# A change to a kernel

A Trainium2 kernel in Tile. Each change is traced through the code before it is run; then its result is given, and at the end why.

## The inputs

From the reference program:

~~~python
D_MODEL = 1024
BATCH = 1
SEQ = 1024
DEPTH = 2
DEC_BATCH = 8
DEC_SEQ = 1
PAST_LEN = 8192
PAGE_SIZE = 128
N_EVEN = (DEPTH + 1) // 2
N_ODD = DEPTH // 2
EPS = 1e-6
A_WIDTH = D_MODEL
A_HEAD_DIM = 64
A_HEADS = A_WIDTH // A_HEAD_DIM
A_GROUPS = 2
A_STATE = 128
A_CONV = 4
A_CONV_DIM = A_WIDTH + 2 * A_GROUPS * A_STATE
SSD_CHUNK = 128
B_WIDTH = D_MODEL
B_CHUNK = 128
B_GROUPS = B_WIDTH // 128
C_WIDTH = D_MODEL
C_CONV = 31
D_WIDTH = D_MODEL
D_HEADS = 16
D_BLOCK = D_WIDTH // D_HEADS
D_CONV = 4
LRU_C = 8.0
EVEN_IN = 2 * A_WIDTH + 2 * A_GROUPS * A_STATE + A_HEADS + 3 * B_WIDTH
EVEN_MIX = A_WIDTH + B_WIDTH
EVEN_SPLITS = [A_WIDTH, A_WIDTH + A_CONV_DIM, A_WIDTH + A_CONV_DIM + A_HEADS,
               A_WIDTH + A_CONV_DIM + A_HEADS + B_WIDTH,
               A_WIDTH + A_CONV_DIM + A_HEADS + 2 * B_WIDTH]
ODD_IN = 3 * C_WIDTH + 2 * D_WIDTH
ODD_MIX = C_WIDTH + D_WIDTH
ODD_SPLITS = [C_WIDTH, 2 * C_WIDTH, 3 * C_WIDTH, 3 * C_WIDTH + D_WIDTH]
~~~

The reference program's inputs, by name, type and shape:

~~~text
x_prompt: float32 [1, 1024, 1024]
x_sample: float32 [8, 1, 1024]
state_ssm: float32 [1, 8, 16, 64, 128]
state_ssd_conv: float32 [1, 8, 3, 1536]
state_ccv: float32 [1, 8, 30, 1024]
state_lru_conv: float32 [1, 8, 3, 1024]
state_lru: float32 [1, 8, 1024]
norm_even: float32 [1, 1024]
w_in_even: float32 [1, 1024, 5648]
ssd_conv_w: float32 [1, 4, 1536]
ssd_conv_b: float32 [1, 1536]
ssd_dt_bias: float32 [1, 16]
ssd_a_log: float32 [1, 16]
ssd_d: float32 [1, 16]
ssd_norm: float32 [1, 1024]
gmlp_ln_g: float32 [1, 1024]
gmlp_ln_b: float32 [1, 1024]
gmlp_w_s: float32 [1, 8, 128, 128]
gmlp_b_s: float32 [1, 8, 128]
w_out_even: float32 [1, 2048, 1024]
norm_odd: float32 [1, 1024]
w_in_odd: float32 [1, 1024, 5120]
ccv_w: float32 [1, 31, 1024]
ccv_b: float32 [1, 1024]
ccv_ln_g: float32 [1, 1024]
ccv_ln_b: float32 [1, 1024]
lru_conv_w: float32 [1, 4, 1024]
lru_conv_b: float32 [1, 1024]
lru_wa: float32 [1, 16, 64, 64]
lru_ba: float32 [1, 1024]
lru_wx: float32 [1, 16, 64, 64]
lru_bx: float32 [1, 1024]
lru_lambda: float32 [1, 1024]
w_out_odd: float32 [1, 2048, 1024]
final_norm: float32 [1024]
~~~

## The kernel

This version passes the check below.

~~~python
from contextlib import ExitStack
import concourse.bass as bass
import concourse.tile as tile
from concourse import mybir
from concourse._compat import with_exitstack
from concourse.masks import make_identity
F32 = mybir.dt.float32
F32R = mybir.dt.float32r
AF = mybir.ActivationFunctionType
OP = mybir.AluOpType
P = 128
L = 1024
NS = 8
NT = L + NS
CH = NT // 3
NB = 8
NC = 8
EPS = 1e-6
WPRI = 700
NTAG = {"xy": 8, "bc": 4, "S": 1, "xx": 2, "ce": 1, "cb": 2, "ld": 2, "ws": 2, "mt": 4}
RELU_ACT = 4
TPRI = 60
CPRI = 4000
LPRI = 200
PROW = {}
_r = 0
for _n, _k in (("ssd_norm", 1), ("gmlp_ln_g", 1), ("gmlp_ln_b", 1), ("norm_odd", 1), ("ccv_w", 31), ("ccv_b", 1),
               ("ccv_ln_g", 1), ("ccv_ln_b", 1), ("lru_conv_w", 4), ("lru_conv_b", 1), ("lru_ba", 1), ("lru_bx", 1),
               ("lru_lambda", 1), ("ssd_d", 1), ("ssd_a_log", 1), ("ssd_conv_w", 4), ("ssd_conv_b", 1)):
    PROW[_n] = _r
    _r += _k
PR_ALL = _r
PROW["bc_w"] = _r
PROW["bc_b"] = _r + 4
PR_BC = _r + 5
S_SSD, S_LRUC, S_LRU, S_BC = 0, 24, 48, 56
SR_ALL, SR_BC = 56, 80
@with_exitstack
def tile_trunk(ctx, tc, a, o):
    nc = tc.nc
    V, S, T, G, SY = nc.vector, nc.scalar, nc.tensor, nc.gpsimd, nc.sync
    cp = ctx.enter_context(tc.tile_pool(name="cp", bufs=1))
    wp = ctx.enter_context(tc.tile_pool(name="wp", bufs=2))
    hp = ctx.enter_context(tc.tile_pool(name="hp", bufs=1))
    sp = ctx.enter_context(tc.tile_pool(name="sp", bufs=2))
    pp = ctx.enter_context(tc.tile_pool(name="pp", bufs=1, space=bass.MemoryType.PSUM))
    dp = ctx.enter_context(tc.tile_pool(name="dp", bufs=1, space=bass.MemoryType.DRAM))
    def blk(tag, name, shape=None, dt=F32):
        return hp.tile(shape or [P, NT], dt, name=name, tag=tag, bufs=NTAG[tag])
    def bank(tag, name):
        return pp.tile([P, 512], F32, name=name, tag=tag, bufs=4 if tag == "mm" else 2)
    def dram(name, shape):
        return dp.tile(shape, F32, name=name, tag=name, bufs=1)
    def rowt(name):
        return sp.tile([38, P], F32, name=name, tag="rows", bufs=2)
    def rowb(src, off, n, parts=P):
        return bass.AP(tensor=src.tensor, offset=src.offset + off, ap=[[0, parts], [1, n]])
    def tok(c):
        return (P, c * P) if c < 8 else (NS, L)
    ident = cp.tile([P, P], F32, name="ident")
    make_identity(nc, ident)
    tri = cp.tile([P, P], F32, name="tri")
    one1 = cp.tile([P, 1], F32, name="one1")
    V.memset(one1, 1.0)
    ones = one1.to_broadcast([P, P])
    one1r = cp.tile([P, 1], F32R, name="one1r")
    V.tensor_copy(one1r, one1)
    onesr = one1r.to_broadcast([P, P])
    V.memset(tri, 1.0)
    G.affine_select(out=tri, in_=tri, pattern=[[1, P]], compare_op=OP.is_ge, fill=0.0, base=0, channel_multiplier=-1)
    epsc = cp.tile([P, 1], F32, name="epsc")
    V.memset(epsc, EPS)
    S.activation(sp.tile([P, 1], F32, name="pre", tag="xst"), epsc, AF.Sqrt)
    hnh = cp.tile([P, NB, NT], F32R, name="hnh")
    hnl = cp.tile([P, NB, NT], F32R, name="hnl")
    hn = [(hnh[:, k, :], hnl[:, k, :]) for k in range(NB)]
    def load_w(src, name, tags=None, pri=WPRI):
        with tc.high_priority(pri):
            raw = wp.tile([P, NB, P], F32, name="wr_" + name, tag="wr")
            SY.dma_start(raw, src.rearrange("(k p) c -> p k c", p=P))
            if tags is None:
                wh = wp.tile([P, NB, P], F32R, name="wh_" + name, tag="wh")
                wl = wp.tile([P, NB, P], F32R, name="wl_" + name, tag="wl")
            else:
                wh = blk(tags[0], "wh_" + name, [P, NB, P], F32R)
                wl = blk(tags[1], "wl_" + name, [P, NB, P], F32R)
            S.copy(wh, raw)
            V.tensor_sub(wl, raw, wh.bitcast(F32))
        return wh, wl
    def chunk(w, xs, c, name, evac, k0=0):
        wh, wl = w
        ps = bank("mm", f"mm_{name}_{c if isinstance(c, int) else c[0]}")
        cs = slice(c * CH, (c + 1) * CH) if isinstance(c, int) else slice(*c)
        out = ps[:, :cs.stop - cs.start]
        for i in range(NB):
            k = (i + k0) % NB
            xh, xl = xs[k]
            T.matmul(out, wh[:, k, :], xh[:, cs], start=i == 0, stop=False)
            T.matmul(out, wh[:, k, :], xl[:, cs], start=False, stop=False)
            T.matmul(out, wl[:, k, :], xh[:, cs], start=False, stop=i == NB - 1)
        evac(out, cs)
    def unit(src, xs, name, evac, k0=0):
        w = load_w(src, name)
        for c in range(3):
            chunk(w, xs, c, name, evac, k0)
    def split(src, h, l):
        S.copy(h, src)
        V.tensor_sub(l, src, h.bitcast(F32))
    def act_evac(dst, func, **kw):
        def f(ps, cs):
            S.activation(dst[:, cs], ps, func, **kw)
        return f
    def copy_evac(dst):
        def f(ps, cs):
            S.copy(dst[:, cs], ps)
        return f
    def windows(lo, width):
        out = []
        for w in range(0, width, P):
            m = min(P, width - w)
            out.append((lo + w + m - P, P - m, w))
        return out
    def rstd_bcast(R, s, n, lo, width, name):
        win = windows(lo, width)
        ps = bank("sA", "nst_" + name)
        for i, (w0, _, _) in enumerate(win):
            T.matmul(ps[:, i:i + 1], s[:, w0:w0 + P], one1, start=True, stop=True)
        st = sp.tile([P, 9], F32, name="st_" + name, tag="nst")[:, :len(win)]
        S.activation(st, ps[:, :len(win)], AF.Sqrt, bias=epsc, scale=1.0 / n)
        V.reciprocal(st, st)
        for q in range(0, len(win), 4):
            ps = bank("sA", f"nb_{name}{q}")
            end = 0
            for i in range(q, min(len(win), q + 4)):
                _, i0, w = win[i]
                end = w + P - i0
                T.matmul(ps[:, w - q * P:end - q * P], st[:, i:i + 1].to_broadcast([P, P]), ident[:, i0:], start=True, stop=True)
            S.copy(R[:, lo + q * P:lo + end], ps[:, :end - q * P])
        return R
    def ones_sum(src, width, name, tags):
        h, l = (blk(t, f"s{i}_" + name, [P, width], F32R) for i, t in zip("hl", tags))
        split(src, h, l)
        out = []
        for q in range(0, width, CH):
            ps = bank("sA", f"sum_{name}{q}")[:, :CH]
            T.matmul(ps, onesr, h[:, q:q + CH], start=True, stop=False)
            T.matmul(ps, onesr, l[:, q:q + CH], start=False, stop=True)
            out.append((slice(q, q + CH), ps))
        return out
    def rstd_wide(R, s, n, name, tags):
        for cs, ps in ones_sum(s, NT, name, tags):
            S.activation(R[:, cs], ps, AF.Sqrt, bias=epsc, scale=1.0 / n)
            V.reciprocal(R[:, cs], R[:, cs])
        return R
    x_p, x_s = a["x_prompt"][0], a["x_sample"].rearrange("b t d -> (b t) d")
    w_in_e, w_out_e = a["w_in_even"][0], a["w_out_even"][0]
    w_in_o, w_out_o = a["w_in_odd"][0], a["w_out_odd"][0]
    ZC, XC, DTC, UC, VC, GC = 0, 1024, 2560, 2576, 3600, 4624
    GAC, GBC, GCC, XDC, GDC = 0, 1024, 2048, 3072, 4096
    xts, ws = [], []
    for c in range(9):
        n = P if c < 8 else NS
        xt = blk("xy" if c < 8 else "ws", f"xt{c}", [P, L])
        SY.dma_start(xt[:n], x_p[c * P:(c + 1) * P] if c < 8 else x_s)
        xts.append(xt)
        if c == 0:
            gb = blk("ws", "gb", [P, L])
            SY.dma_start(gb, rowb(a["norm_even"], 0, L))
        if c in (2, 3):
            col = XC + 1024 + (c - 2) * 256
            ws.append(load_w(w_in_e[:, col:col + P], "BC"[c - 2] + "0", None, 0))
    rws = [blk("cb", "rw_B0"), blk("cb", "rw_C0")]
    def bc_chunk(c):
        for i in range(2):
            chunk(ws[i], hn, c, "BC"[i] + "0", copy_evac(rws[i]))
    def x_norm(c):
        n = P if c < 8 else NS
        xt = xts[c]
        xn = blk("mt", f"xn{c}", [P, L])
        st = sp.tile([P, 1], F32, name=f"xst{c}", tag="xst")
        S.activation(xn[:n], xt[:n], AF.Square, accum_out=st[:n])
        S.activation(st[:n], st[:n], AF.Sqrt, bias=epsc[:n], scale=1.0 / L)
        V.reciprocal(st[:n], st[:n])
        V.scalar_tensor_tensor(xn[:n], xt[:n], st[:n], gb[:n], op0=OP.mult, op1=OP.mult)
        for q in range(2):
            ps = bank(("sA", "sB")[q], f"xnT{c}{q}")
            for i in range(4):
                j = q * 4 + i
                T.transpose(ps[:, i * P:i * P + n], xn[:n, j * P:(j + 1) * P], ident[:n, :n])
            src = ps.rearrange("p (i t) -> p i t", i=4)[:, :, :n]
            dh = hnh[:, q * 4:q * 4 + 4, c * P:c * P + n]
            S.copy(dh, src)
            V.tensor_sub(hnl[:, q * 4:q * 4 + 4, c * P:c * P + n], src, dh.bitcast(F32))
    res0 = dram("res0", [NB, P, NT])
    def keep_x(cs):
        for c in cs:
            n = P if c < 8 else NS
            xo = blk("ld", f"xo{c}", [P, NB, P])
            for q in range(2):
                ps = bank("mm" if c == 0 else "sB", f"xT{c}{q}")
                for i in range(4):
                    j = q * 4 + i
                    T.transpose(ps[:, i * P:i * P + n], xts[c][:n, j * P:(j + 1) * P], ident[:n, :n])
                S.copy(xo[:, q * 4:q * 4 + 4, :n], ps.rearrange("p (i t) -> p i t", i=4)[:, :, :n])
            SY.dma_start(res0[:, :, c * P:c * P + n].rearrange("j p t -> p j t"), xo[:, :, :n])
    for c in range(9):
        x_norm(c)
        if c == 0:
            keep_x((0,))
    pc = cp.tile([P, NB, PR_BC], F32, name="pc")
    sc = cp.tile([P, NB, SR_BC], F32, name="sc")
    def pcol(name, j, k=0):
        return pc[:, j, PROW[name] + k:PROW[name] + k + 1]
    def load_params():
        pr = blk("bc", "pr", [P, L])
        hrow = sp.tile([2, 16], F32, name="hrow", bufs=1)
        SY.dma_start(hrow[0:1], a["ssd_d"])
        SY.dma_start(hrow[1:2], a["ssd_a_log"])
        for name, r in PROW.items():
            if name in ("bc_w", "bc_b", "ssd_d", "ssd_a_log"):
                continue
            src = a[name]
            if name == "ssd_conv_w":
                SY.dma_start(pr[r:r + 4], src[0, :, :L])
                SY.dma_start(pr[PROW["bc_w"]:PROW["bc_w"] + 4, :512], src[0, :, L:])
            elif name == "ssd_conv_b":
                SY.dma_start(pr[r:r + 1], src[:, :L])
                SY.dma_start(pr[PROW["bc_b"]:PROW["bc_b"] + 1, :512], src[:, L:])
            elif len(src.shape) == 3:
                SY.dma_start(pr[r:r + src.shape[1]], src[0])
            else:
                SY.dma_start(pr[r:r + 1], src)
        hexp = blk("bc", "hexp", [2, 16, 64])
        V.tensor_copy(hexp, hrow[:, :, None].to_broadcast([2, 16, 64]))
        SY.dma_start(pr[PROW["ssd_d"]:PROW["ssd_d"] + 2], hexp.rearrange("p h e -> p (h e)"))
        sr = blk("bc", "sr", [P, L])
        ssc = a["state_ssd_conv"][0].rearrange("b k c -> (b k) c")
        SY.dma_start(sr[S_SSD:S_SSD + 24], ssc[:, :L])
        SY.dma_start(sr[S_LRUC:S_LRUC + 24], a["state_lru_conv"][0].rearrange("b k c -> (b k) c"))
        SY.dma_start(sr[S_LRU:S_LRU + 8], a["state_lru"][0])
        SY.dma_start(sr[S_BC:S_BC + 24, :512], ssc[:, L:])
        for t, dst, rb, ra in ((pr, pc, PR_BC, PR_ALL), (sr, sc, SR_BC, SR_ALL)):
            for q in range(2):
                R = rb if q == 0 else ra
                ps = bank("sA", f"pct{rb}{q}")
                for i in range(4):
                    j = q * 4 + i
                    T.transpose(ps[:, i * P:i * P + R], t[:R, j * P:(j + 1) * P], ident[:R, :R])
                V.tensor_copy(dst[:, q * 4:q * 4 + 4, :R], ps.rearrange("p (i t) -> p i t", i=4)[:, :, :R])
    def tail_rows(t, lo, n, name, *outs):
        ps = bank("sA", "tl_" + name)
        T.transpose(ps[:n, :P], t[:, lo:lo + n], ident)
        rows = rowt("rows_" + name)
        S.copy(rows[:n], ps[:n, :P])
        i = 0
        for dst in outs:
            m = dst.shape[0]
            SY.dma_start(dst, rows[i:i + m])
            i += m
    def conv4(rw, dst, w, bcol, srow, j):
        pw, pb = PROW[w], PROW[bcol]
        col = lambda k: pc[:, j, pw + k:pw + k + 1]
        S.activation(dst, rw, AF.Identity, bias=pc[:, j, pb:pb + 1], scale=col(3))
        st = sc[:, j, srow:srow + 24].rearrange("p (b k) -> p k b", k=3)
        for k in range(3):
            V.scalar_tensor_tensor(dst[:, L:], st[:, k, :], col(k), dst[:, L:], op0=OP.mult, op1=OP.add)
        for k in range(3):
            d = 3 - k
            V.scalar_tensor_tensor(dst[:, d:L], rw[:, :L - d], col(k), dst[:, d:L], op0=OP.mult, op1=OP.add)
    def x_post(rw, col, j, bc, dst, name):
        conv4(rw, dst, "bc_w" if bc else "ssd_conv_w", "bc_b" if bc else "ssd_conv_b", S_BC if bc else S_SSD, j)
        S.activation(dst, dst, AF.Silu)
        tail_rows(rw, L - 3, 11, name, o["ssd_conv_prompt"][0, 0, :, col:col + P], o["ssd_conv_sample"][0, :, 2, col:col + P])
    def x_unit(col, j, bc, dst, name):
        rw = blk("mt", f"rw_{name}")
        unit(w_in_e[:, XC + col:XC + col + P], hn, name, copy_evac(rw))
        x_post(rw, col, j, bc, dst, name)
    Bm, Cm, xy = [None, None], [None, None], [None] * 8
    bcs = dram("bcs", [4, NS, P])
    def b_unit(g):
        Bm[g] = blk("bc", f"B{g}")
        x_unit(1024 + g * P, g, True, Bm[g], f"B{g}")
    def c_unit(g):
        Cm[g] = blk("bc", f"C{g}")
        x_unit(1280 + g * P, 2 + g, True, Cm[g], f"C{g}")
    def bc_rows(g):
        ps = bank("sA", f"bcs{g}")
        T.transpose(ps[:NS, :P], Bm[g][:, L:], ident)
        T.transpose(ps[:NS, P:2 * P], Cm[g][:, L:], ident)
        for i in range(2):
            t = rowt(f"bcr{g}{i}")
            S.copy(t[:NS], ps[:NS, i * P:(i + 1) * P])
            SY.dma_start(bcs[2 * g + i], t[:NS])
    def xj(j):
        xy[j] = blk("xy", f"x{j}")
        x_unit(j * P, j, False, xy[j], f"x{j}")
    load_params()
    Bm[0], Cm[0] = blk("bc", "B0"), blk("bc", "C0")
    for c in range(3):
        bc_chunk(c)
    x_post(rws[0], 1024, 0, True, Bm[0], "B0")
    x_post(rws[1], 1280, 2, True, Cm[0], "C0")
    dt = cp.tile([P, 144], F32, name="dt")
    dA = cp.tile([P, 128], F32, name="dA")
    csv = cp.tile([P, 128], F32, name="csv")
    dec = cp.tile([P, 128], F32, name="dec")
    dtot = cp.tile([P, 128], F32, name="dtot")
    sel = cp.tile([32, 16], F32, name="sel")
    dtb = cp.tile([P, 16], F32, name="dtb")
    ea = cp.tile([P, 16], F32, name="ea")
    csd = dram("csd", [8, 16, P])
    def softplus(dst, t, n, name):
        tm = blk("ld", "spt_" + name, [P, 4, n])
        e, s, s2, p = (tm[:, i, :] for i in range(4))
        V.scalar_tensor_tensor(e, t, -1.0, t, op0=OP.mult, op1=OP.max)
        S.activation(e, e, AF.Exp, scale=-1.0)
        V.tensor_scalar(s, e, 2.0, None, op0=OP.add)
        V.reciprocal(s, s)
        V.tensor_mul(s, s, e)
        V.tensor_mul(s2, s, s)
        V.tensor_scalar(p, s2, 1.0 / 15.0, None, op0=OP.mult)
        for q in (13.0, 11.0, 9.0, 7.0, 5.0, 3.0):
            V.scalar_tensor_tensor(p, p, 1.0 / q, s2, op0=OP.add, op1=OP.mult)
        V.scalar_tensor_tensor(p, p, 1.0, s, op0=OP.add, op1=OP.mult)
        V.tensor_scalar(e, t, 0.0, None, op0=OP.max)
        V.scalar_tensor_tensor(dst, p, 2.0, e, op0=OP.mult, op1=OP.add)
    def dt_unit():
        draw = blk("mt", "draw", [32, NT])
        with tc.high_priority(WPRI):
            raw = wp.tile([P, NB, 16], F32, name="wr_dt", tag="wr")
            SY.dma_start(raw, w_in_e[:, DTC:DTC + 16].rearrange("(k p) c -> p k c", p=P))
            whl = wp.tile([P, NB, 32], F32R, name="wh_dt", tag="wh")
            S.copy(whl[:, :, :16], raw)
            V.tensor_sub(whl[:, :, 16:], raw, whl[:, :, :16].bitcast(F32))
        for c in range(3):
            ps = bank("mm", f"mm_dt{c}")
            cs = slice(c * CH, (c + 1) * CH)
            for k, (xh, xl) in enumerate(hn):
                T.matmul(ps[:32, :CH], whl[:, k, :], xh[:, cs], start=k == 0, stop=False)
                T.matmul(ps[:16, :CH], whl[:, k, :16], xl[:, cs], start=False, stop=k == NB - 1)
            S.copy(draw[:, cs], ps[:32, :CH])
        V.tensor_add(sel, ident[:32, :16], ident[:32, 16:32])
        SY.dma_start(dtb, rowb(a["ssd_dt_bias"], 0, 16))
        ear = blk("mt", "ear", [P, 16])
        SY.dma_start(ear, rowb(a["ssd_a_log"], 0, 16))
        S.activation(ea, ear, AF.Exp)
        ps = bank("sA", "dtT")
        T.matmul(ps[:, 128:144], draw[:, :P], sel, start=True, stop=True)
        for c in range(9):
            n, lo = tok(c)
            T.matmul(ps[:n, c * 16:(c + 1) * 16], draw[:, lo:lo + n], sel, start=True, stop=True)
        dtr = blk("ld", "dtr", [P, 144])
        V.tensor_add(dtr.rearrange("p (c h) -> p c h", h=16), ps[:, :144].rearrange("p (c h) -> p c h", h=16),
                     dtb[:, None, :].to_broadcast([P, 9, 16]))
        softplus(dt, dtr, 144, "dt")
        V.scalar_tensor_tensor(dA.rearrange("p (c h) -> p c h", h=16), dt[:, :128].rearrange("p (c h) -> p c h", h=16),
                               -1.0, ea[:, None, :].to_broadcast([P, 8, 16]), op0=OP.mult, op1=OP.mult)
        ps = bank("sA", "cs")
        T.matmul(ps[:, :128], tri, dA, start=True, stop=True)
        T.matmul(ps[:, 128:256], ones, dA, start=True, stop=True)
        V.tensor_copy(csv, ps[:, :128])
        V.tensor_sub(dec, ps[:, 128:256], csv)
        S.activation(dec, dec, AF.Exp)
        S.activation(dtot, ps[:, 128:256], AF.Exp)
        csT = blk("ld", "csT", [16, 8, P])
        for q in range(2):
            ps = bank("sA", f"csT{q}")
            for i in range(4):
                c = q * 4 + i
                T.matmul(ps[:16, i * P:(i + 1) * P], dA[:, c * 16:(c + 1) * 16], tri, start=True, stop=True)
            S.copy(csT[:, q * 4:q * 4 + 4, :], ps[:16].rearrange("p (i t) -> p i t", i=4))
        SY.dma_start(csd.rearrange("c h l -> h c l"), csT)
    st2 = blk("S", "st2", [P, 2, 512])
    def ssd_group(g):
        h0 = g * 8
        st = st2[:, g, :]
        for c in range(NC):
            cs = slice(c * P, (c + 1) * P)
            tg = f"{g}_{c}"
            hs = c * 16 + h0
            cb_b = blk("cb", "csb" + tg, [P, 8, P])
            SY.dma_start(cb_b, rowb(csd, (c * 16 + h0) * P, 8 * P).rearrange("p (h l) -> p h l", h=8))
            px = bank("sB", "px" + tg)
            for i in range(4):
                T.transpose(px[:, i * P:(i + 1) * P], xy[g * 4 + i][:, cs], ident)
            x0 = sp.tile([P, 8, 64], F32, name="x0" + tg, tag="x0", bufs=1)
            V.tensor_mul(x0, px.rearrange("p (h e) -> p h e", h=8), dt[:, hs:hs + 8, None].to_broadcast([P, 8, 64]))
            x1 = blk("xx", "x1" + tg, [P, 2, 8, 64], F32R)
            pd = bank("sB", "pd" + tg)
            V.tensor_mul(pd.rearrange("p (h e) -> p h e", h=8), x0, dec[:, hs:hs + 8, None].to_broadcast([P, 8, 64]))
            xh, xl = (x1[:, i].rearrange("p h e -> p (h e)") for i in range(2))
            split(pd, xh, xl)
            pb = bank("sB", "pb" + tg)
            T.transpose(pb[:, :P], Bm[g][:, cs], ident)
            T.matmul(pb[:, P:2 * P], Bm[g][:, cs], Cm[g][:, cs], start=True, stop=True)
            bth, btl = (sp.tile([P, P], F32R, name=f"bt{i}" + tg, tag="bt" + i, bufs=1) for i in "hl")
            split(pb[:, :P], bth, btl)
            cbm = sp.tile([P, P], F32, name="cbm" + tg, tag="cbm", bufs=1)
            V.tensor_mul(cbm, pb[:, P:2 * P], tri)
            if c:
                ce = blk("ce", "ce" + tg, [P, 8, P])
                S.activation(ce, cb_b, AF.Exp)
                V.tensor_mul(ce, ce, Cm[g][:, None, cs].to_broadcast([P, 8, P]))
            for h in range(8):
                if h < RELU_ACT:
                    S.activation(cb_b[:, h, :], cb_b[:, h, :], AF.Relu, bias=csv[:, hs + h:hs + h + 1], scale=-1.0)
                else:
                    V.tensor_scalar(cb_b[:, h, :], cb_b[:, h, :], csv[:, hs + h:hs + h + 1], 0.0, op0=OP.subtract, op1=OP.min)
            if RELU_ACT:
                S.activation(cb_b[:, :RELU_ACT], cb_b[:, :RELU_ACT], AF.Exp, scale=-1.0)
            if RELU_ACT < 8:
                S.activation(cb_b[:, RELU_ACT:], cb_b[:, RELU_ACT:], AF.Exp)
            V.tensor_mul(cb_b, cb_b, cbm[:, None, :].to_broadcast([P, 8, P]))
            py = bank("sB", "py" + tg)
            for h in range(8):
                r0 = (h % 2) * 64
                dst = py[r0:r0 + 64, (h // 2) * P:(h // 2 + 1) * P]
                T.matmul(dst, x0[:, h, :], cb_b[:, h, :], start=True, stop=c == 0)
                if c:
                    T.matmul(dst, st[:, h * 64:(h + 1) * 64], ce[:, h, :], start=False, stop=True)
            for i in range(4):
                j = g * 4 + i
                V.scalar_tensor_tensor(xy[j][:, cs], xy[j][:, cs], pcol("ssd_d", j), py[:, i * P:(i + 1) * P],
                                       op0=OP.mult, op1=OP.add)
            pn = bank("sB", "pn" + tg)
            T.matmul(pn, bth, xh, start=True, stop=False)
            T.matmul(pn, bth, xl, start=False, stop=False)
            T.matmul(pn, btl, xh, start=False, stop=True)
            if c == 0:
                S.copy(st, pn)
            else:
                s3 = st.rearrange("p (h e) -> p h e", h=8)
                V.tensor_mul(s3, s3, dtot[:, hs:hs + 8, None].to_broadcast([P, 8, 64]))
                V.tensor_add(st, st, pn)
            yield
        pf = bank("sB", f"pf{g}")
        for i in range(4):
            T.transpose(pf[:, i * P:(i + 1) * P], st[:, i * P:(i + 1) * P], ident)
        so = blk("cb", f"so{g}", [P, 4, P])
        S.copy(so, pf.rearrange("p (i n) -> p i n", i=4))
        SY.dma_start(o["ssm_prompt"][0, 0, h0:h0 + 8].rearrange("(i h) p n -> (h p) i n", h=2), so)
    dtc = cp.tile([P, NB, NS], F32, name="dtc")
    dAc = cp.tile([P, NB, NS], F32, name="dAc")
    def sample_dt():
        ps = bank("sA", "dtc")
        dx = blk("ld", "dx", [NS, NS, 16])
        V.tensor_mul(dx, ident[:NS, :NS, None].to_broadcast([NS, NS, 16]), dt[:NS, None, 128:144].to_broadcast([NS, NS, 16]))
        T.matmul(ps[:, :P], ones[:NS], dx.rearrange("p b h -> p (b h)"), start=True, stop=True)
        bc = ps[:, :P].rearrange("p (b j e) -> p e j b", b=NS, e=2)
        for e in range(2):
            V.tensor_copy(dtc[e * 64:(e + 1) * 64], bc[e * 64:(e + 1) * 64, e])
        eac = sp.tile([P, NB], F32, name="eac", bufs=1)
        S.activation(eac, pc[:, :, PROW["ssd_a_log"]], AF.Exp)
        V.scalar_tensor_tensor(dAc, dtc, -1.0, eac[:, :, None].to_broadcast([P, NB, NS]), op0=OP.mult, op1=OP.mult)
        S.activation(dAc, dAc, AF.Exp)
    def ssd_sample(g):
        bb = blk("xx", f"bb{g}", [P, NS, P])
        SY.dma_start(bb, rowb(bcs, 2 * g * NS * P, NS * P).rearrange("p (b n) -> p b n", b=NS))
        cb = blk("xx", f"cbb{g}", [P, NS, P])
        SY.dma_start(cb, rowb(bcs, (2 * g + 1) * NS * P, NS * P).rearrange("p (b n) -> p b n", b=NS))
        for i in range(4):
            j = g * 4 + i
            h = blk("cb", f"h0_{j}", [P, NS, P])
            SY.dma_start(h, a["state_ssm"][0, :, 2 * j:2 * j + 2].rearrange("b h p n -> (h p) b n"))
            xd = sp.tile([P, 2, NS], F32, name=f"xds{j}", tag="xds")
            V.tensor_mul(xd[:, 0], xy[j][:, L:], dtc[:, j, :])
            V.tensor_mul(h, h, dAc[:, j, :, None].to_broadcast([P, NS, P]))
            t = blk("ce", f"hb{j}", [P, NS, P])
            V.tensor_mul(t, bb, xd[:, 0, :, None].to_broadcast([P, NS, P]))
            V.tensor_add(h, h, t)
            SY.dma_start(o["ssm_sample"][0, :, 2 * j:2 * j + 2].rearrange("b h p n -> (h p) b n"), h)
            V.tensor_mul(t, h, cb)
            V.tensor_reduce(xd[:, 1], t, axis=mybir.AxisListType.X, op=OP.add)
            V.scalar_tensor_tensor(xy[j][:, L:], xy[j][:, L:], pcol("ssd_d", j), xd[:, 1], op0=OP.mult, op1=OP.add)
            yield
    vd = dram("vd", [NB, P, NB, P])
    vsd = dram("vsd", [NS, L])
    bst = blk("ws", "bst", [P, NB, NB, 6])
    mv = cp.tile([P, NB, 2], F32, name="mv")
    vsT = cp.tile([P, NB, NS], F32, name="vsT")
    def v_unit(j):
        t = blk("mt", f"vg{j}")
        unit(w_in_e[:, VC + j * P:VC + (j + 1) * P], hn, f"v{j}", copy_evac(t))
        S.activation(t, t, AF.Gelu_apprx_tanh)
        return lambda: v_post(j, t)
    def v_post(j, t):
        stg = blk("mt", f"vstg{j}", [P, NB, P])
        for q in range(2):
            ps = bank("sA", f"vT{j}{q}")
            for i in range(4):
                c = q * 4 + i
                T.transpose(ps[:, i * P:(i + 1) * P], t[:, c * P:(c + 1) * P], ident)
            S.copy(stg[:, q * 4:q * 4 + 4, :], ps.rearrange("p (i t) -> p i t", i=4))
        for c in range(8):
            V.bn_stats(bst[:, c, j, :], stg[:, c, :])
        SY.dma_start(vd[j], stg)
        ps = bank("sA", f"vTs{j}")
        T.transpose(ps[:NS, :P], t[:, L:], ident)
        r = rowt(f"vsr{j}")
        S.copy(r[:NS], ps[:NS, :P])
        SY.dma_start(vsd[:, j * P:(j + 1) * P], r[:NS])
    def v_norm():
        for c in range(8):
            V.bn_aggr(mv[:, c, :], bst[:, c].rearrange("p j s -> p (j s)"))
        S.activation(mv[:, :, 1], mv[:, :, 1], AF.Sqrt, bias=epsc)
        V.reciprocal(mv[:, :, 1], mv[:, :, 1])
        vs = blk("mt", "vs", [NS, L])
        SY.dma_start(vs, vsd)
        b2 = sp.tile([NS, 2, 6], F32, name="vsb", bufs=1)
        for q in range(2):
            V.bn_stats(b2[:, q, :], vs[:, q * 512:(q + 1) * 512])
        m2 = sp.tile([NS, 2], F32, name="vsm", bufs=1)
        V.bn_aggr(m2, b2.rearrange("p q s -> p (q s)"))
        S.activation(m2[:, 1:2], m2[:, 1:2], AF.Sqrt, bias=epsc[:NS])
        V.reciprocal(m2[:, 1:2], m2[:, 1:2])
        V.tensor_scalar(vs, vs, m2[:, 0:1], m2[:, 1:2], op0=OP.subtract, op1=OP.mult)
        ps = bank("sA", "vsT")
        for j in range(8):
            T.transpose(ps[:, j * NS:(j + 1) * NS], vs[:, j * P:(j + 1) * P], ident[:NS, :NS])
        V.tensor_copy(vsT, ps[:, :64].rearrange("p (j b) -> p j b", j=NB))
        lgb = blk("mt", "lgb", [NS, L])
        SY.dma_start(lgb, rowb(a["gmlp_ln_g"], 0, L, NS))
        V.tensor_mul(vs, lgb, vs)
        lbb = blk("mt", "lbb", [NS, L])
        SY.dma_start(lbb, rowb(a["gmlp_ln_b"], 0, L, NS))
        V.tensor_add(vs, vs, lbb)
        SY.dma_start(o["gmlp_v_sample"].rearrange("a b t d -> (a b t) d"), vs)
    w00 = cp.tile([P, NB], F32, name="w00")
    gw = cp.tile([P, NB], F32, name="gw")
    mixw = {}
    def mix_weights():
        wsr = blk("ld", "wsr", [P, NB, P])
        SY.dma_start(wsr, a["gmlp_w_s"][0].rearrange("g t s -> t g s"))
        wsT = blk("ws", "wsT", [P, NB, P])
        for q in range(2):
            ps = bank("sA", f"wsT{q}")
            for i in range(4):
                T.transpose(ps[:, i * P:(i + 1) * P], wsr[:, q * 4 + i, :], ident)
            V.tensor_mul(wsT[:, q * 4:q * 4 + 4, :], ps.rearrange("p (i t) -> p i t", i=4),
                         tri[:, None, :].to_broadcast([P, 4, P]))
        bsb = blk("ld", "bsb", [P, NB, P])
        SY.dma_start(bsb, rowb(a["gmlp_b_s"], 0, L).rearrange("p (g t) -> p g t", g=NB))
        biasT = blk("ws", "biasT", [P, NB, P])
        for q in range(2):
            ps = bank("sA", f"rs{q}")
            T.matmul(ps, ones, wsT[:, q * 4:q * 4 + 4, :].rearrange("p g t -> p (g t)"), start=True, stop=True)
            for i in range(4):
                g = q * 4 + i
                V.scalar_tensor_tensor(biasT[:, g, :], ps[:, i * P:(i + 1) * P], pcol("gmlp_ln_b", g), bsb[:, g, :],
                                       op0=OP.mult, op1=OP.add)
        SY.dma_start(w00, bass.AP(tensor=a["gmlp_w_s"].tensor, offset=a["gmlp_w_s"].offset, ap=[[0, P], [P * P, NB]]))
        V.tensor_mul(gw, w00, pc[:, :, PROW["gmlp_ln_g"]])
        mixw["w"], mixw["b"] = wsT, biasT
    mbd = dram("mbd", [NB, P, NT])
    def u_unit(g):
        u = blk("mt", f"u{g}")
        unit(w_in_e[:, UC + g * P:UC + (g + 1) * P], hn, f"u{g}", copy_evac(u))
        S.activation(u, u, AF.Gelu_apprx_tanh)
        vl = blk("ld", f"vl{g}", [P, NB, P])
        SY.dma_start(vl, vd[g])
        for c in range(8):
            V.tensor_scalar(vl[:, c, :], vl[:, c, :], mv[:, c, 0:1], mv[:, c, 1:2], op0=OP.subtract, op1=OP.mult)
        return u, vl
    def g_unit(g, u, vl):
        wsT, biasT = mixw["w"], mixw["b"]
        s = blk("mt", f"sg{g}")
        unit(w_in_e[:, GC + g * P:GC + (g + 1) * P], hn, f"g{g}", act_evac(s, AF.Silu))
        V.tensor_mul(u, u, s)
        for q in range(2):
            ps = bank("sA", f"mx{g}{q}")
            for i in range(4):
                T.matmul(ps[:, i * P:(i + 1) * P], vl[:, q * 4 + i, :], wsT[:, g, :], start=True, stop=True)
            V.scalar_tensor_tensor(s[:, q * 512:(q + 1) * 512].rearrange("p (i t) -> p i t", i=4),
                                   ps.rearrange("p (i t) -> p i t", i=4), pcol("gmlp_ln_g", g),
                                   biasT[:, g:g + 1, :].to_broadcast([P, 4, P]), op0=OP.mult, op1=OP.add)
        V.scalar_tensor_tensor(s[:, L:], vsT[:, g, :], gw[:, g:g + 1], biasT[:, g, 0:1].to_broadcast([P, NS]),
                               op0=OP.mult, op1=OP.add)
        V.tensor_mul(u, u, s)
        SY.dma_start(mbd[g], u)
    dt_unit()
    for j in range(4):
        xj(j)
    sample_dt()
    bc_rows(0)
    def after(gens):
        while gens:
            try:
                next(gens[0])
                return
            except StopIteration:
                gens.pop(0)
    def run(seq, gens):
        post = None
        for f, *args in seq:
            nxt = f(*args)
            if post:
                post()
            post = nxt
            after(gens)
        if post:
            post()
    gens = [ssd_group(0)]
    run([(keep_x, range(1, 9)), (v_unit, 0), (b_unit, 1), (v_unit, 1), (c_unit, 1), (xj, 4), (v_unit, 2), (xj, 5), (v_unit, 3), (xj, 6),
         (v_unit, 4), (xj, 7)], gens)
    while gens:
        after(gens)
    bc_rows(1)
    gens = [ssd_group(1), ssd_sample(0), ssd_sample(1)]
    run([(v_unit, 5), (v_unit, 6), (v_unit, 7)], gens)
    v_norm()
    mix_weights()
    SY.dma_start(o["ssd_conv_sample"][0, :, 0:2, :], a["state_ssd_conv"][0, :, 1:3, :])
    SY.dma_start(o["ccv_sample"][0, :, 0:29, :], a["state_ccv"][0, :, 1:30, :])
    SY.dma_start(o["lru_conv_sample"][0, :, 0:2, :], a["state_lru_conv"][0, :, 1:3, :])
    for g in range(8):
        u, vl = u_unit(g)
        after(gens)
        g_unit(g, u, vl)
        after(gens)
    while gens:
        after(gens)
    def z_unit(j):
        t = blk("mt", f"sz{j}")
        unit(w_in_e[:, ZC + j * P:ZC + (j + 1) * P], hn, f"z{j}", act_evac(t, AF.Silu))
        V.tensor_mul(xy[j], xy[j], t)
        S.activation(t, xy[j], AF.Square)
        return t
    atags = (("bc", "xx"), ("bc", "xx"), ("bc", "ce"), ("bc", "ws"))
    dtags = (("mt", "xx"), ("mt", "xx"), ("mt", "ld"), ("mt", "ld"))
    def pair(tags, i, name):
        return blk(tags[i][0], "h_" + name, dt=F32R), blk(tags[i][1], "l_" + name, dt=F32R)
    def reload(src, dst, tag, name):
        t = blk(tag, name)
        SY.dma_start(t, src)
        split(t, *dst)
    def gated(j, R):
        V.scalar_tensor_tensor(xy[j], xy[j], pcol("ssd_norm", j), R, op0=OP.mult, op1=OP.mult)
    mb, ma = [None] * 8, [None] * 8
    for g in range(2):
        acc = None
        for i in range(4):
            t = z_unit(g * 4 + i)
            if acc is None:
                acc = t
            else:
                V.tensor_add(acc, acc, t)
            if g == 1:
                mb[i] = pair(atags, i, f"mb{i}")
                reload(mbd[i], mb[i], "ld", f"mbl{i}")
        if g == 0:
            R = rstd_wide(blk("mt", f"R{g}"), acc, 512, f"ga{g}", ("cb", "cb"))
            for j in range(4):
                gated(j, R)
    for i in range(4):
        mb[4 + i] = hn[i]
        reload(mbd[4 + i], mb[4 + i], "ld", f"mbl{4 + i}")
    late = {}
    def ob_full(j, t):
        SY.dma_start(res1[j], t)
        if j == 1:
            late["R"] = rstd_wide(blk("mt", "R1"), acc, 512, "ga1", ("mt", "mt"))
        elif 2 <= j < 6:
            i = j - 2
            gated(4 + i, late["R"])
            ma[4 + i] = hn[4 + i]
            split(xy[4 + i], *ma[4 + i])
    def out_pass(w, row0, mixes, res, name, dst, k0=0, extra=(), full=None, part=None, cuts=(0, 1, 2)):
        nb = NB - (len(extra) + 2 if extra else 0)
        def prep(j, tags=None, pri=WPRI):
            wt = load_w(w[row0:row0 + L, j * P:(j + 1) * P], f"{name}{j}", tags, pri)
            t = dst(j)
            SY.dma_start(t, res[j])
            def evac(ps, cs):
                V.tensor_add(t[:, cs], ps, t[:, cs])
            return wt, t, evac
        for j in range(nb):
            wt, t, evac = prep(j)
            for c in range(3):
                chunk(wt, mixes, c, f"{name}{j}", evac, k0)
            full(j, t)
        us = [prep(j, (None, None, *extra)[j - nb]) for j in range(nb, NB)]
        for c in cuts if us else ():
            for i, (wt, t, evac) in enumerate(us):
                chunk(wt, mixes, c, f"{name}{nb + i}", evac, k0)
            part(c, [(nb + i, t) for i, (_, t, _) in enumerate(us)])
    res1, res2, res3 = (dram(f"res{i}", [NB, P, NT]) for i in (1, 2, 3))
    def store_to(dst):
        return lambda j, t: SY.dma_start(dst[j], t)
    out_pass(w_out_e, 1024, mb, res0, "ob", lambda j: blk("cb", f"rb{j}"), full=ob_full)
    for i in range(4):
        ma[i] = pair(atags, i, f"ma{i}")
        split(xy[i], *ma[i])
    xT2 = [None] * NB
    nrm = {}
    def xdst(j):
        xT2[j] = blk("xy", f"x2_{j}")
        return xT2[j]
    def oa_full(j, t):
        SY.dma_start(res2[j], t)
        sq = blk("mt", f"sq{j}")
        S.activation(sq, t, AF.Square)
        if j == 0:
            nrm["acc"] = sq
        else:
            V.tensor_add(nrm["acc"], nrm["acc"], sq)
    a_cuts = ((0, 392), (392, 776), (776, NT))
    half = lambda i, n: slice(i % 2 * (NT // 2), i % 2 * (NT // 2) + n)
    def oa_part(c, ts):
        lo, hi = c
        cs, w = slice(lo, hi), hi - lo
        acc = nrm["acc"]
        if lo == 0:
            nrm["sq"] = blk("mt", "sqp")
        for i, (j, t) in enumerate(ts):
            sq = nrm["sq"][:, half(i, w)]
            S.activation(sq, t[:, cs], AF.Square)
            V.tensor_add(acc[:, cs], acc[:, cs], sq)
            if hi == NT:
                SY.dma_start(res2[j], t)
        if lo == 0:
            nrm["R"] = blk("mt", "Rodd")
            nrm["tmp"] = blk("mt", "hntmp")
        R = nrm["R"]
        rstd_bcast(R, acc, 1024, lo, w, f"odd{lo}")
        for j in range(NB):
            tmp = nrm["tmp"][:, half(j, w)]
            V.scalar_tensor_tensor(tmp, xT2[j][:, cs], pcol("norm_odd", j), R[:, cs], op0=OP.mult, op1=OP.mult)
            split(tmp, hnh[:, j, cs], hnl[:, j, cs])
    out_pass(w_out_e, 0, ma, res1, "oa", xdst, 4, (("ld", "ld"), ("S", "ws")), oa_full, oa_part, a_cuts)
    ccd = dram("ccd", [4, P, NT])
    cs_t = {}
    mdd = dram("mdd", [NB, P, NT])
    cvec = cp.tile([P, NB, 2], F32, name="cvec")
    nl = sp.tile([P, NB], F32, name="nl", bufs=1)
    V.tensor_scalar(nl, pc[:, :, PROW["lru_lambda"]], -1.0, None, op0=OP.mult)
    spl = sp.tile([P, NB], F32, name="spl", bufs=1)
    softplus(spl, nl, NB, "lam")
    V.tensor_scalar(cvec[:, :, 0], spl, -8.0, None, op0=OP.mult)
    V.tensor_scalar(cvec[:, :, 1], spl, 8.0, None, op0=OP.mult)
    gwt = blk("S", "gwt", [P, 2, NB, 64])
    for m, wn in enumerate(("lru_wa", "lru_wx")):
        src = a[wn][0].rearrange("(j e) i o -> e i j o", e=2)
        for e in range(2):
            SY.dma_start(gwt[e * 64:(e + 1) * 64, m], src[e])
    def gates(j, xc, r, gi):
        rows = [slice(e * 64, (e + 1) * 64) for e in range(2)]
        pgs = [[bank(tag, f"gt{j}{c}{e}") for e in range(2)] for c, tag in enumerate(("mm", "sB", "sA"))]
        for c in range(3):
            cs = slice(c * CH, (c + 1) * CH)
            for m in range(2):
                for e in range(2):
                    T.matmul(pgs[c][e][rows[e ^ m], :CH], gwt[rows[e], m, j, :], xc[rows[e], cs], start=True, stop=True)
        for m, (t, bn) in enumerate(((r, "lru_ba"), (gi, "lru_bx"))):
            for c in range(3):
                cs = slice(c * CH, (c + 1) * CH)
                for e in range(2):
                    S.activation(t[rows[e], cs], pgs[c][e][rows[e ^ m], :CH], AF.Sigmoid, bias=pcol(bn, j)[rows[e]])
    def c_block(j, mid):
        sb = blk("xy", f"gl{j}")
        wb = load_w(w_in_o[:, GBC + j * P:GBC + (j + 1) * P], f"gb{j}")
        wa = load_w(w_in_o[:, GAC + j * P:GAC + (j + 1) * P], f"ga{j}")
        eb = act_evac(sb, AF.Sigmoid)
        def ea_(ps, cs):
            V.tensor_mul(sb[:, cs], ps, sb[:, cs])
        if j == 0:
            for c in range(3):
                chunk(wb, hn, c, f"gb{j}", eb)
                chunk(wa, hn, c, f"ga{j}", ea_)
        else:
            for c in range(3):
                chunk(wb, hn, c, f"gb{j}", eb)
            mid()
            for c in range(3):
                chunk(wa, hn, c, f"ga{j}", ea_)
        js = slice(j * P, (j + 1) * P)
        tail_rows(sb, L - 30, 38, f"cc{j}", o["ccv_prompt"][0, 0, :, js], o["ccv_sample"][0, :, 29, js])
        conv31(j, sb)
    def conv31(j, gl):
        w = lambda k: pcol("ccv_w", j, k)
        c = blk("bc", f"c{j}")
        S.activation(c, gl, AF.Identity, bias=pcol("ccv_b", j), scale=w(30))
        rows = blk("ce", f"ccs{j}", [120, 2, P])
        SY.dma_start(rows, a["state_ccv"][0, :, :, j * P:(j + 1) * P].rearrange("(i b) k c -> (b k) i c", i=2))
        ps = bank("sB", f"ccsT{j}")
        for i in range(2):
            T.transpose(ps[:, i * 120:(i + 1) * 120], rows[:, i, :], ident[:120, :120])
        pr_ = blk("ce", f"ccp{j}", [P, NS, 30])
        V.tensor_mul(pr_, ps[:, :240].rearrange("p (b k) -> p b k", k=30),
                     pc[:, j:j + 1, PROW["ccv_w"]:PROW["ccv_w"] + 30].to_broadcast([P, NS, 30]))
        rd = sp.tile([P, NS], F32, name=f"ccr{j}", tag="ccr")
        V.tensor_reduce(rd, pr_, axis=mybir.AxisListType.X, op=OP.add)
        V.tensor_add(c[:, L:], c[:, L:], rd)
        with tc.high_priority(-CPRI):
            for k in range(29, -1, -1):
                d = 30 - k
                V.scalar_tensor_tensor(c[:, d:L], gl[:, :L - d], w(k), c[:, d:L], op0=OP.mult, op1=OP.add)
        cs_t[j] = c
        if j == 0:
            cs_t["acc"] = blk("ws", "cacc")
            S.copy(cs_t["acc"], c)
        else:
            V.tensor_add(cs_t["acc"], cs_t["acc"], c)
        if j < 4:
            SY.dma_start(ccd[j], c)
    def d_block(j):
        js = slice(j * P, (j + 1) * P)
        rw = blk("mt", f"rwd{j}")
        unit(w_in_o[:, XDC + j * P:XDC + (j + 1) * P], hn, f"xd{j}", copy_evac(rw))
        tail_rows(rw, L - 3, 11, f"lc{j}", o["lru_conv_prompt"][0, 0, :, js], o["lru_conv_sample"][0, :, 2, js])
        xc = blk("mt", f"xc{j}")
        conv4(rw, xc, "lru_conv_w", "lru_conv_b", S_LRUC, j)
        sgd = blk("ld", f"sgd{j}")
        unit(w_in_o[:, GDC + j * P:GDC + (j + 1) * P], hn, f"gd{j}", act_evac(sgd, AF.Silu))
        return lambda: d_post(j, js, rw, xc, sgd)
    def d_post(j, js, rw, xc, sgd):
        gi = blk("xx", f"gi{j}")
        gates(j, xc, rw, gi)
        r = rw
        V.tensor_mul(gi, gi, xc)
        av = xc
        S.activation(av, r, AF.Exp, scale=cvec[:, j, 0:1])
        S.activation(r, r, AF.Tanh, scale=cvec[:, j, 1:2])
        hv = blk("mt", f"hv{j}")
        S.activation(hv, av, AF.Square)
        V.scalar_tensor_tensor(r, hv, 1.0, r, op0=OP.add, op1=OP.mult)
        S.activation(r, r, AF.Sqrt)
        V.tensor_mul(gi, gi, r)
        V.tensor_tensor_scan(hv[:, :L], av[:, :L], gi[:, :L], 0.0, op0=OP.mult, op1=OP.add)
        V.tensor_mul(hv[:, L:], av[:, L:], sc[:, j, S_LRU:S_LRU + NS])
        V.tensor_add(hv[:, L:], hv[:, L:], gi[:, L:])
        with tc.high_priority(-LPRI):
            tail_rows(hv, L - 1, 9, f"lh{j}", o["lru_prompt"][0, :, js], o["lru_sample"][0, :, js])
        V.tensor_mul(hv, hv, sgd)
        SY.dma_start(mdd[j], hv)
    post = lambda: None
    for j in range(NB):
        c_block(j, post)
        post = d_block(j)
    sgc, md, mc = [], [None] * 8, [None] * 8
    for j in range(NB):
        t = blk("xy" if j < 7 else "S", f"sgc{j}")
        unit(w_in_o[:, GCC + j * P:GCC + (j + 1) * P], hn, f"gc{j}", act_evac(t, AF.Silu))
        if j == 0:
            post()
        sgc.append(t)
        if j >= 4:
            i = j - 4
            md[i] = pair(dtags, i, f"md{i}")
            reload(mdd[i], md[i], "cb", f"mdl{i}")
    for i in range(4):
        md[4 + i] = hn[i]
        reload(mdd[4 + i], md[4 + i], "cb", f"mdl{4 + i}")
    mean = cs_t["acc"]
    for cs, ps in ones_sum(mean, NT, "cln", ("xy", "ce")):
        S.activation(mean[:, cs], ps, AF.Copy, scale=1.0 / L)
    var = None
    for i, j in enumerate((4, 5, 6, 7, 0, 1, 2, 3)):
        t = blk(("xy", "ce")[i % 2], f"cq{j}")
        if j < 4:
            SY.dma_start(t, ccd[j])
            V.tensor_sub(t, t, mean)
            S.activation(t, t, AF.Square)
        else:
            V.tensor_sub(cs_t[j], cs_t[j], mean)
            S.activation(t, cs_t[j], AF.Square)
        if var is None:
            var = blk("ws", "cvar")
            S.copy(var, t)
        else:
            V.tensor_add(var, var, t)
    rstd = rstd_wide(var, var, L, "var", ("xy", "ce"))
    for j in (4, 5, 6, 7, 0, 1, 2, 3):
        if j < 4:
            t = blk("bc", f"cr{j}")
            SY.dma_start(t, ccd[j])
            V.tensor_sub(t, t, mean)
        else:
            t = cs_t[j]
        V.tensor_mul(t, t, rstd)
        S.activation(t, t, AF.Silu, bias=pcol("ccv_ln_b", j), scale=pcol("ccv_ln_g", j))
        V.tensor_mul(sgc[j], sgc[j], t)
        if j >= 4:
            mc[j] = hn[j]
            split(sgc[j], *mc[j])
    out_pass(w_out_o, 1024, md, res2, "od", lambda j: blk("cb", f"rd{j}"), full=store_to(res3))
    for j in range(4):
        mc[j] = pair(dtags, j, f"mc{j}")
        split(sgc[j], *mc[j])
    fb = blk("ws", "fb", [P, L])
    SY.dma_start(fb, rowb(a["final_norm"], 0, L))
    xT3 = [None] * NB
    def x3dst(j):
        xT3[j] = blk("xy", f"x3_{j}")
        return xT3[j]
    fin = {}
    def final_half(c, q, early=False):
        n, lo = tok(c)
        if q == 0:
            fin[c] = (blk(("ce", "S", "ws")[c % 3], f"y{c}", [P, L]),
                      sp.tile([P, 3], F32, name=f"fst{c}", tag="fst", bufs=3), [])
        y, st, pss = fin[c]
        qs = slice(q * 512, (q + 1) * 512)
        ps = bank({2: "mm", 5: "sB", 7: "sB", 1: "sB", 4: "sB"}.get(c, "sA"), f"fT{c}{q}")
        for i in range(4):
            T.transpose(ps[:n, i * P:(i + 1) * P], xT3[q * 4 + i][:, lo:lo + n], ident)
        S.activation(y[:n, qs], ps[:n], AF.Square, accum_out=st[:n, q:q + 1])
        if early:
            V.tensor_mul(y[:n, qs], ps[:n], fb[:n, qs])
            ps = None
        pss.append(ps)
    def final_tok(c, parts=1):
        n, lo = tok(c)
        y, st, pss = fin[c]
        dst = o["y_prompt"][0, lo:lo + n] if c < 8 else o["y_sample"].rearrange("b t d -> (b t) d")
        V.tensor_add(st[:n, 2:3], st[:n, 0:1], st[:n, 1:2])
        S.activation(st[:n, 2:3], st[:n, 2:3], AF.Sqrt, bias=epsc[:n], scale=1.0 / L)
        V.reciprocal(st[:n, 2:3], st[:n, 2:3])
        for q in range(2):
            qs = slice(q * 512, (q + 1) * 512)
            if pss[q] is None:
                S.activation(y[:n, qs], y[:n, qs], AF.Copy, scale=st[:n, 2:3])
            else:
                V.scalar_tensor_tensor(y[:n, qs], pss[q][:n], st[:n, 2:3], fb[:n, qs], op0=OP.mult, op1=OP.mult)
            if parts == 2:
                SY.dma_start(dst[:, qs], y[:n, qs])
        if parts == 1:
            SY.dma_start(dst, y[:n])
    cuts = ((640, NT), (0, 384), (384, 640))
    toks = ((8, 5, 6, 7), (0, 1, 2), (3, 4))
    def oc_part(c, ts):
        i = cuts.index(c)
        for t in toks[i]:
            if i < 2:
                final_half(t, 0)
            with tc.high_priority(TPRI if i == 2 else 0):
                final_half(t, 1)
            final_tok(t, 1 + (i == 2))
        if i == 1:
            for t in toks[2]:
                final_half(t, 0, True)
    out_pass(w_out_o, 0, mc, res3, "oc", x3dst, 4, (("bc", "bc"), ("bc", "bc")), lambda j, t: None, oc_part, cuts)
_INS = ['x_prompt', 'x_sample', 'state_ssm', 'state_ssd_conv', 'state_ccv', 'state_lru_conv', 'state_lru',
        'norm_even', 'w_in_even', 'ssd_conv_w', 'ssd_conv_b', 'ssd_dt_bias', 'ssd_a_log', 'ssd_d', 'ssd_norm',
        'gmlp_ln_g', 'gmlp_ln_b', 'gmlp_w_s', 'gmlp_b_s', 'w_out_even',
        'norm_odd', 'w_in_odd', 'ccv_w', 'ccv_b', 'ccv_ln_g', 'ccv_ln_b',
        'lru_conv_w', 'lru_conv_b', 'lru_wa', 'lru_ba', 'lru_wx', 'lru_bx', 'lru_lambda', 'w_out_odd', 'final_norm']
_OUTS = [('y_prompt', (1, 1024, 1024)), ('y_sample', (8, 1, 1024)), ('ssm_prompt', (1, 1, 16, 64, 128)),
         ('ssm_sample', (1, 8, 16, 64, 128)), ('ssd_conv_prompt', (1, 1, 3, 1536)), ('ssd_conv_sample', (1, 8, 3, 1536)),
         ('gmlp_v_sample', (1, 8, 1, 1024)), ('ccv_prompt', (1, 1, 30, 1024)), ('ccv_sample', (1, 8, 30, 1024)),
         ('lru_conv_prompt', (1, 1, 3, 1024)), ('lru_conv_sample', (1, 8, 3, 1024)), ('lru_prompt', (1, 1, 1024)),
         ('lru_sample', (1, 8, 1024))]
def kernel(**inputs):
    import numpy as np
    import concourse.bacc as bacc
    from concourse.bass_utils import run_bass_kernel_spmd
    nc = bacc.Bacc("TRN2", target_bir_lowering=False, num_devices=1)
    arrays, a, o = {}, {}, {}
    for name in _INS:
        v = np.ascontiguousarray(inputs[name])
        arrays[f"in_{name}_dram"] = v
        src = nc.dram_tensor(f"in_{name}_dram", v.shape, mybir.dt.from_np(v.dtype), kind="ExternalInput").ap()
        a[name] = src.rearrange("(o d) -> o d", o=1) if len(v.shape) == 1 else src
    for i, (name, shape) in enumerate(_OUTS):
        o[name] = nc.dram_tensor(f"out_{i}_dram", shape, F32, kind="ExternalOutput").ap()
    with tile.TileContext(nc, schedule_with_timeline_sim=True) as tc:
        tile_trunk(tc, a, o)
    r = run_bass_kernel_spmd(nc, [arrays], core_ids=[0])
    return tuple(r.results[0][f"out_{i}_dram"] for i in range(len(_OUTS)))
~~~

## The check

Each version is built for the chip and then run in the instruction-level simulator with its race detector on. The run must end, and the outputs must be finite and agree with the reference within bounds. A version can fail by a data race, a semaphore race, a deadlock, NaN or inf, wrong values, a read of memory that it has not written, or a refusal by the build. The simulator fills memory that was never written with NaN and refuses most reads of bytes that still belong to an earlier tile. Tile gives a tile its slot at its first write; tiles of one tag take their slots in the order in which the code first writes them, while other ready work may be reordered; a deadlock over slots is found when the kernel is built.

## Change 1, to the kernel above

~~~diff
--- before.py
+++ after.py
@@ -305,7 +305,6 @@
     csv = cp.tile([P, 128], F32, name="csv")
     dec = cp.tile([P, 128], F32, name="dec")
     dtot = cp.tile([P, 128], F32, name="dtot")
-    sel = cp.tile([32, 16], F32, name="sel")
     dtb = cp.tile([P, 16], F32, name="dtb")
     ea = cp.tile([P, 16], F32, name="ea")
     csd = dram("csd", [8, 16, P])
@@ -325,33 +324,28 @@
         V.tensor_scalar(e, t, 0.0, None, op0=OP.max)
         V.scalar_tensor_tensor(dst, p, 2.0, e, op0=OP.mult, op1=OP.add)
     def dt_unit():
-        draw = blk("mt", "draw", [32, NT])
         with tc.high_priority(WPRI):
             raw = wp.tile([P, NB, 16], F32, name="wr_dt", tag="wr")
             SY.dma_start(raw, w_in_e[:, DTC:DTC + 16].rearrange("(k p) c -> p k c", p=P))
             whl = wp.tile([P, NB, 32], F32R, name="wh_dt", tag="wh")
             S.copy(whl[:, :, :16], raw)
             V.tensor_sub(whl[:, :, 16:], raw, whl[:, :, :16].bitcast(F32))
-        for c in range(3):
-            ps = bank("mm", f"mm_dt{c}")
-            cs = slice(c * CH, (c + 1) * CH)
-            for k, (xh, xl) in enumerate(hn):
-                T.matmul(ps[:32, :CH], whl[:, k, :], xh[:, cs], start=k == 0, stop=False)
-                T.matmul(ps[:16, :CH], whl[:, k, :16], xl[:, cs], start=False, stop=k == NB - 1)
-            S.copy(draw[:, cs], ps[:32, :CH])
-        V.tensor_add(sel, ident[:32, :16], ident[:32, 16:32])
         SY.dma_start(dtb, rowb(a["ssd_dt_bias"], 0, 16))
         ear = blk("mt", "ear", [P, 16])
         SY.dma_start(ear, rowb(a["ssd_a_log"], 0, 16))
         S.activation(ea, ear, AF.Exp)
-        ps = bank("sA", "dtT")
-        T.matmul(ps[:, 128:144], draw[:, :P], sel, start=True, stop=True)
-        for c in range(9):
+        ps = bank("mm", "mm_dt")
+        for c in (8, *range(8)):
             n, lo = tok(c)
-            T.matmul(ps[:n, c * 16:(c + 1) * 16], draw[:, lo:lo + n], sel, start=True, stop=True)
+            o0 = c * 32
+            for k, (xh, xl) in enumerate(hn):
+                T.matmul(ps[:n, o0:o0 + 32], xh[:, lo:lo + n], whl[:, k, :], start=k == 0, stop=False)
+                T.matmul(ps[:n, o0:o0 + 16], xl[:, lo:lo + n], whl[:, k, :16], start=False, stop=k == NB - 1)
         dtr = blk("ld", "dtr", [P, 144])
-        V.tensor_add(dtr.rearrange("p (c h) -> p c h", h=16), ps[:, :144].rearrange("p (c h) -> p c h", h=16),
-                     dtb[:, None, :].to_broadcast([P, 9, 16]))
+        d3 = dtr.rearrange("p (c h) -> p c h", h=16)
+        p3 = ps[:, :288].rearrange("p (c h) -> p c h", h=32)
+        V.tensor_add(d3, p3[:, :, :16], dtb[:, None, :].to_broadcast([P, 9, 16]))
+        V.tensor_add(d3, d3, p3[:, :, 16:])
         softplus(dt, dtr, 144, "dt")
         V.scalar_tensor_tensor(dA.rearrange("p (c h) -> p c h", h=16), dt[:, :128].rearrange("p (c h) -> p c h", h=16),
                                -1.0, ea[:, None, :].to_broadcast([P, 8, 16]), op0=OP.mult, op1=OP.mult)
~~~

### Trace

1. The hunks.
- Hunk 1 removes the `cp` tile `sel` [32, 16].
- Hunk 2a removes `draw` (tag "mt"), the three `mm_dt{c}` banks (tag "mm"), their ScalarE copies and the `tensor_add` that wrote `sel`.
- Hunk 2b replaces bank `dtT` (tag "sA") by one bank `mm_dt` (tag "mm"), drops the matmul into `ps[:, 128:144]`, and loops c = 8, 0..7 with `hn` as stationary operand and `whl` as moving operand, 32 columns per chunk.
- Hunk 2c replaces one `V.tensor_add` by two, which read `p3 = ps[:, :288]` viewed as [128, 9, 32] and write `dtr` (tag "ld").

2. Removed names. `sel` and `draw` occur only inside `dt_unit`, and every use is among the removed lines. No dangling name remains.

3. Pool tags. "mt" has 4 slots and loses one tile, `draw`; `ear` stays. "mm" (4 slots) takes one tile where it took three. "sA" loses `dtT`. Could the new "mm" tile wait in a cycle? `mm_dt` is released by the two adds into `dtr`, which needs an "ld" slot. Earlier "ld" tiles: only `xo0` from `keep_x((0,))`, released by its own DMA to `res0`. With 2 slots `dtr` gets one, and `spt_dt` follows once `xo0` is stored. "wh" (2 slots): `wh_B0` and `wh_C0` are released by `bc_chunk`, `wh_dt` follows, and its readers need only `hn` and an "mm" slot. No cycle forms.

4. Removed waits. The ScalarE copies to `draw` chained TensorE to ScalarE to TensorE. The new chain is `whl` (ScalarE, VectorE) and `hn` to TensorE, then `ps` to VectorE. All are tile accesses whose semaphores Tile generates, and there is no hand-written wait in the diff.

5. Shapes and operands of the matmuls. `T.matmul(ps[:n, o0:o0 + 32], xh[:, lo:lo + n], whl[:, k, :], ...)`: stationary [K=128, M=n], moving [128, 32], output [n, 32]. Second: stationary `xl[:, lo:lo + n]`, moving `whl[:, k, :16]`, output [n, 16]. Both operands are F32R tiles in SBUF, and the output is fp32 PSUM starting at partition 0. For c = 8, `tok` gives (8, 1024), columns 1024:1032 of `NT` = 1032, in range. The highest output column is 8·32 + 32 = 288 of 512, inside one bank. The Trainium skill does not say whether a float32r matmul with 8 stationary columns is refused, so this point stays open.

6. Who wrote the operands. `x_norm(c)` writes `hnh[:, q*4:q*4+4, c*P:c*P+n]` and the same range of `hnl` for c = 0..8, covering columns 0:1032. `S.copy(whl[:, :, :16], raw)` and `V.tensor_sub(whl[:, :, 16:], ...)` cover all 32 columns for all k. Every matmul input is written.

7. Accumulation bits, run by hand. Nine groups share one bank, each opened with `start=k == 0`. Does a later start spoil an earlier sum? The Trainium skill's page "PSUM — Partial Sum Buffer" states that a first matmul clears the written-bits of the whole bank on the quadrants it writes, leaves the data alone, and that matmuls start and complete in program order.
- c = 8: k = 0 clears quadrant 0, writes partitions 0:8, columns 256:288. The second matmul adds into 256:272. Trips k = 1..7 add. 16 matmuls in all.
- c = 0: k = 0 clears the bits of the bank and writes partitions 0:128, columns 0:32. The sum in 256:288 stays as data.
- c = 4: columns 128:160. c = 7: columns 224:256.
As written, each group is finished before the next one starts, so no group is open when its bits are cleared. The groups write disjoint columns, and the printed lines do not show whether Tile could interleave them; that is noted and left. `stop` falls on the 16-column matmul only, and the same skill page gives the last flag no effect.

8. Arithmetic. Columns 0:16 of a chunk hold xh·wh + xl·wh, columns 16:32 hold xh·wl. `d3 = p3[:, :, :16] + dtb`, then `+ p3[:, :, 16:]`, gives the three-term product plus bias with tokens on partitions and `(c h)` on the free axis, the layout that `dt[:, hs:hs + 8]` expects with `hs = c * 16 + h0`. Each add has a single PSUM input. For written elements the values are right.

9. Coverage of `ps`. After the loop the written region is:
- columns 0:256, partitions 0:128 (c = 0..7, n = 128);
- columns 256:288, partitions 0:8 only (c = 8, n = `NS` = 8).
The reads are `p3[:, :, :16]` and `p3[:, :, 16:]` with `p3 = ps[:, :288]`, all 128 partitions and all nine chunks. Chunk 8 of these is columns 256:272 and 272:288 on partitions 0:128. Who writes partitions 8:128 of columns 256:288 under the name `mm_dt`? No line does. The c = 0 trip covers columns 0:32, and no memset touches the bank.

10. What covered this before. The removed line `T.matmul(ps[:, 128:144], draw[:, :P], sel, start=True, stop=True)` filled all 128 partitions of the sample chunk's columns, and c = 8 then overwrote the first 8. The new code keeps the full-partition read and has no such filler. Moving c = 8 to the front changes the order only.

11. What those bytes hold. "mm" tiles before `mm_dt`, in order of first write: `xT00` and `xT01` (`keep_x((0,))`, four transposes each, 128 partitions, columns 0:512), then `mm_B0_0`, `mm_C0_0`, `mm_B0_1`, `mm_C0_1`, `mm_B0_2`, `mm_C0_2` (128 partitions, columns 0:344, since `CH` = 344). `mm_dt` is the ninth tile on four slots. Each of the eight wrote columns 256:288 on all 128 partitions. If the slot was used, the 120 × 32 elements still belong to an earlier tile, and the simulator refuses the read at the first `V.tensor_add(d3, p3[:, :, :16], ...)`. A slot never used is possible only if reuse skipped it throughout; the read would then be of unwritten memory, filled with NaN.

12. Downstream. `softplus(dt, dtr, 144, "dt")` processes all partitions, but columns 128:144 of `dt` are consumed only by `dt[:NS, None, 128:144]` in `sample_dt`, and `dA` uses `dt[:, :128]`. The stray elements would reach no output, so the fault lies in the read itself and not in the final values.

13. Space. SBUF shrinks by `sel`; the tag sizes are set by larger tiles. PSUM stays at 4 + 2 + 2 banks.

14. Weighing. First stands the read of steps 9 to 11: partitions 8:128, columns 256:288 of `mm_dt` are read and never written under that tile, on every schedule. A build refusal of the new matmul form (step 5) would come earlier, but no printed line shows one. Interleaved groups (step 7) are only a possibility. The forecast is that the build goes through and the simulator stops at the first add on `p3`, on bytes left by an earlier "mm" tile.

Verdict before the run: it reads memory that it has not written, or goes out of bounds (chance of passing: 6 in 100).

### Result

The version read memory that it had not written, or went out of bounds.

~~~text
RuntimeError: Attempt to read data for psum tensor mm_dt_589 (id: 33) accessed memory that's potentially conflicting with
  - mm_B0_1_429 (line 51, id: 27)
~~~

## Trying a fix

Steps 9 to 11 found it: `mm_dt_589` (id 33) is read on partitions 8:128 of columns 256:288, still owned by `mm_B0_1_429` (id 27). A full-height matmul must fill them first; narrower adds would leave `softplus` reading unwritten `dtr`.

~~~diff
--- before.py
+++ after.py
@@ -336,4 +336,5 @@
         S.activation(ea, ear, AF.Exp)
         ps = bank("mm", "mm_dt")
+        T.matmul(ps[:, 256:288], hn[0][0][:, :P], whl[:, 0, :], start=True, stop=True)
         for c in (8, *range(8)):
             n, lo = tok(c)
~~~

The filler writes all 128 partitions of the sample chunk's 32 columns with finite products, and the c = 8 group then overwrites partitions 0:8, as its first matmul has `start` set. Later starts clear bits but keep data. No tile is added. The remaining risk is the form with 8 stationary float32r columns, or groups interleaved within the bank; neither has shown in the run so far, so a pass is likely. Chance of passing: 88 in 100.

The patched version passed the check.

The run confirms that the filler gives the sample chunk's 32 columns defined values on every partition, and it cures the fault (simulator only, not run on a chip). It gives up nothing but one extra matmul and brings back the kind of filler that the change removed. "must fill them first" is too strong: adds over partitions 0:8 for that chunk would also do, if the rest of `dtr[:, 128:]` were written.

## Why change 1 failed

The deciding rule is the simulator's, and the message shows it: most reads, this `V.tensor_add` among them, may not take bytes that still belong to an earlier tile, even if no output depends on them. Before the change, `T.matmul(ps[:, 128:144], draw[:, :P], sel, start=True, stop=True)` protected the full-partition read.

By the code only the checker objects: what is computed from the stale values stays in `dt[:, 128:144]`, of which `sample_dt` reads the first `NS` partitions (not run on a chip).

The trace in hindsight. Steps 9 to 11 decided it and hold. One step slips in wording: step 2 says that `sel` occurs only inside `dt_unit`, but `sel = cp.tile([32, 16], F32, name="sel")`, removed by hunk 1, stood outside it; the conclusion that no dangling name remains holds. Step 5's doubt is settled for the build, which accepted the 8-column stationary matmul. Step 11's alternative of an unused slot is excluded by the message. Step 7 left interleaved groups open; the patched version keeps nine groups in one bank, after the filler, and passed in the simulator, which follows the written-bits. Step 3's forecast of no slot cycle held, since the kernel built.

To carry over. When matmuls with different output heights share one PSUM tile, compare the partitions each matmul writes with the partitions the evacuating instruction reads, column range by column range. If the evacuation is narrowed instead, the skipped part of its SBUF destination has to be written when a later instruction reads that part.
